# A change to a kernel

A Trainium2 kernel in raw Bass. Each change is traced through the code before it is run; then its result is given, and at the end why.

## The inputs

From the reference program:

~~~python
D_MODEL = 1024
BATCH = 1
SEQ = 512
DEPTH = 2
GRID_W = 64
CTX_LEN = 256
N_EVEN = (DEPTH + 1) // 2
N_ODD = DEPTH // 2
EPS = 1e-6
ROPE_BASE = 10000.0
RET_HEADS = 4
RET_DK = 128
RET_DV = 128
RET_CHUNK = 128
RET_QK = RET_HEADS * RET_DK
RET_VW = RET_HEADS * RET_DV
LRU_WIDTH = 512
LRU_BLOCKS = 8
LRU_BLOCK = LRU_WIDTH // LRU_BLOCKS
LRU_CONV = 4
LRU_C = 8.0
AB_SPLITS = (RET_QK, 2 * RET_QK, 2 * RET_QK + RET_VW, 2 * RET_QK + 2 * RET_VW,
             2 * RET_QK + 2 * RET_VW + LRU_WIDTH)
AB_IN = 2 * RET_QK + 2 * RET_VW + 2 * LRU_WIDTH
AB_MIX = RET_VW + LRU_WIDTH
MLA_HEADS = 16
MLA_NOPE = 64
MLA_ROPE = 32
MLA_V = 64
MLA_Q_RANK = 384
MLA_KV_RANK = 256
MLA_IN = MLA_Q_RANK + MLA_KV_RANK + MLA_ROPE
MLA_Q_BLOCK = 128
MLA_SCALE = (MLA_NOPE + MLA_ROPE) ** -0.5
MOE_GROUPS = 4
MOE_PER_GROUP = 8
MOE_EXPERTS = MOE_GROUPS * MOE_PER_GROUP
MOE_TOPK = 2
MOE_HIDDEN = 512
MOE_BLOCK = 128
kernel_name = 'hybrid_retention_rglru_mla_hmoe_dit'
~~~

The reference program's inputs, by name, type and shape:

~~~text
x: float32 [1, 512, 1024]
c: float32 [1, 1024]
ctx: float32 [1, 256, 1024]
c_ctx: float32 [1024]
ada_w: float32 [2, 1024, 6144]
ada_b: float32 [2, 6144]
norm_g: float32 [2, 2, 1024]
ab_w_in: float32 [1, 1024, 3072]
ab_w_out: float32 [1, 1024, 1024]
ret_decay_logit: float32 [1, 2, 4]
lru_conv_w: float32 [1, 4, 512]
lru_conv_b: float32 [1, 512]
lru_gate_w: float32 [1, 2, 2, 8, 64, 64]
lru_gate_b: float32 [1, 2, 2, 512]
lru_lambda: float32 [1, 2, 512]
mla_w_in: float32 [1, 1024, 672]
mla_q_norm_g: float32 [1, 384]
mla_kv_norm_g: float32 [1, 256]
mla_w_uq: float32 [1, 384, 1536]
mla_w_ukv: float32 [1, 256, 2048]
mla_w_out: float32 [1, 1024, 1024]
moe_group_w: float32 [2, 1024, 4]
moe_group_b: float32 [2, 4]
moe_expert_w: float32 [2, 1024, 32]
moe_expert_b: float32 [2, 32]
moe_w_gate: float32 [2, 32, 1024, 512]
moe_w_up: float32 [2, 32, 1024, 512]
moe_w_down: float32 [2, 32, 512, 1024]
final_norm_g: float32 [1024]
~~~

## The kernel

This version passes the check below. Parts that the changes do not touch are left out, as marked.

~~~python
import math
from contextlib import ExitStack
import numpy as np
import concourse.bass as bass
from concourse import mybir
F32 = mybir.dt.float32
I32 = mybir.dt.int32
ALU = mybir.AluOpType
ACT = mybir.ActivationFunctionType
AX = mybir.AxisListType.X
P = 128
DM = 1024
SEQ = 512
CTX = 256
TOK = CTX + SEQ
DEPTH = 2
KD = DM // P
CT = CTX // P
NT = TOK // P
# ... lines 20 to 22 left out
RH, RD = 4, 128
LW = 512
LT = LW // P
# ... lines 26 to 32 left out
G, EPG = 4, 8
E = G * EPG
HID = 512
HT_N = HID // P
CAP = P
ROUTES = G + E
BLOCKS = E + 2 * NT - 1
NONE = 4096
class Chain:
    def __init__(self, eng, sem, base=0):
        self.eng, self.sem, self.n = eng, sem, base
# ... lines 44 to 47 left out
class Scope:
    def __init__(self, nc, tag):
        self.nc, self.tag, self.stack, self.sems = nc, tag, ExitStack(), []
# ... lines 51 to 58 left out
    def sb(self, name, shape, dt=F32, side=None):
        return self.stack.enter_context(self.nc.sbuf_tensor(f"{self.tag}_{name}", shape, dt, side=side))
    def ps(self, name, shape, dt=F32):
        return self.stack.enter_context(self.nc.psum_tensor(f"{self.tag}_{name}", shape, dt))
    def sem(self, name):
        self.sems.append(self.nc.alloc_semaphore(f"{self.tag}_{name}"))
        return self.sems[-1]
# ... lines 66 to 68 left out
    V = nc.vector
# ... lines 70 to 75 left out
def constants(nc, c):
    with Scope(nc, "const") as s:
# ... lines 78 to 80 left out
        def _(pool):
            nc.gpsimd.memset(c.ident[:], 0.0).then_inc(zeroed, 1)
# ... lines 83 to 89 left out
def carve(space):
    used = [0]
    def piece(_name, shape):
        size = math.prod(shape[1:])
        part = space[:, used[0]:used[0] + size]
        used[0] += size
        if len(shape) == 3:
            return part.rearrange("p (a b) -> p a b", a=shape[1])
        if len(shape) == 4:
            return part.rearrange("p (a b c) -> p a b c", a=shape[1], b=shape[2])
        return part
    return piece
class RowNorm:
    def __init__(self, nc, c, a, s, t0, x_ready, sb):
        self.nc, self.c, self.a, self.t0, self.x_ready, self.T = nc, c, a, t0, x_ready, NT - t0
        T = self.T
        self.g = sb("ng", [P, DM])
        self.junk = sb("njunk", [P, DM])
        self.ms, self.root, self.rstd, self.tmp = (s.sb(n, [P, T]) for n in ("nms", "nroot", "nrstd", "ntmp"))
        self.eps = s.sb("neps", [P, 1])
        self.g_ready, self.eps_set, self.sq_done, self.root_done = (
            s.sem(n) for n in ("norm_g_ready", "norm_eps_set", "norm_sq_done", "norm_root_done"))
    def square(self, act, t):
        nc, col = self.nc, slice(t, t + 1)
        if t == 0:
            act.wait_ge(self.eps_set, 1)
        self.x_ready(act, t)
        nc.scalar.activation(self.junk[:], self.c.X[:, self.t0 + t, :], ACT.Square,
                             accum_out=self.ms[:, col]).then_inc(self.sq_done, 1)
        act.wait_ge(self.sq_done, t + 1)
        nc.scalar.activation(self.root[:, col], self.ms[:, col], ACT.Sqrt, scale=1.0 / DM,
                             bias=self.eps[:]).then_inc(self.root_done, 1)
    def inverse(self, dve, link, t):
        col = slice(t, t + 1)
# ... lines 124 to 188 stand in the diff
            V.memset(self.eps[:], EPS).then_inc(self.eps_set, 1)
        dve.wait_ge(self.g_ready, 16)
        dve.wait_ge(self.m_ready, 16 * len(self.streams))
        for st in self.streams:
# ... lines 193 to 235 stand in the diff
    link(V.tensor_tensor(tmp, rstd, rstd, ALU.mult))
    link(V.tensor_tensor(tmp, tmp, ms, ALU.mult))
    link(V.tensor_scalar(tmp, tmp, -0.5, 1.5, ALU.mult, ALU.add))
    link(V.tensor_tensor(rstd, rstd, tmp, ALU.mult))
# ... lines 240 to 243 left out
def load_rows(eng, c, a, ready):
    for t in range(NT):
        rows = a["ctx"][0, t * P:(t + 1) * P, :] if t < CT else a["x"][0, (t - CT) * P:(t - CT + 1) * P, :]
        eng.dma_start(c.X[:, t, :], rows).then_inc(ready[t], 16)
def ab_project(nc, c, a, k, hT, rows, u, yT, space):
    with Scope(nc, "abp") as s:
        S = 2
        RB = 3
# ... lines 252 to 255 left out
        NB = NC + 4 * LT
        NL = NB + 2 * LT
        laid = s.sb("laid", [NL, P])
# ... lines 259 to 265 left out
        RI = s.sb("ri", [P, 4 * TOK])
        R, I = ([RI[:, (2 * n + i) * TOK:(2 * n + i + 1) * TOK] for i in range(2)] for n in range(2))
# ... lines 268 to 291 left out
        scale, shift = s.sb("scale", [P, 2, KD]), s.sb("shift", [P, 2, KD])
        eps = s.sb("eps", [P, 1])
        ms, root, rstd, tmp = (s.sb(n, [P, NT]) for n in ("ms", "root", "rstd", "tmp"))
        ps = [s.ps(f"ps{i}", [P, 512]) for i in range(RB)]
# ... lines 296 to 302 left out
        w_ready = [s.sem(f"w_ready{i}") for i in range(S)]
# ... lines 304 to 339 left out
        def load_bias(eng, r, buf, ready):
            l, cols = ada_columns(r)
# ... lines 342 to 344 left out
        def _(sp):
# ... lines 346 to 349 left out
            def ada_chunk(r, kk, buf, ready):
                l, cols = ada_columns(r)
# ... lines 352 to 355 left out
            def clear_slots(b):
                lo = 0 if b >= E else P // 8
# ... lines 358 to 376 left out
            for i in range(len(groups)):
# ... lines 378 to 382 left out
                for n in range(len(ADA_AT)):
                    if ADA_AT[n] == i:
# ... lines 385 to 388 left out
                        if n % KD == KD - 1:
                            r = 1 + n // KD
                            l, cols = ada_columns(r)
# ... lines 392 to 669 left out
    def __init__(self, sync, early, gpsimd, vector, scalar, done):
        self.sync, self.early, self.gpsimd, self.vector, self.scalar, self.done = sync, early, gpsimd, vector, scalar, done
def small_tables(nc, a, k, s, lam, take, dm):
# ... lines 673 to 678 left out
        s.sem(n) for n in ("ready", "io", "e_in", "e_out", "tchain", "lg_ready", "xi_done", "dm_done", "dcols"))
# ... lines 680 to 700 left out
        link = Chain(dve, chain)
        V = nc.vector
# ... lines 703 to 720 left out
        link(V.scalar_tensor_tensor(out=k.sp[:], in0=acc[:], scalar=2.0, in1=z[:], op0=ALU.mult, op1=ALU.add))
# ... lines 722 to 729 left out
    def scalar(act):
# ... lines 731 to 735 left out
        for d in range(2):
            for h in range(RH):
                lg = k.lg[:, d * RH + h:d * RH + h + 1]
# ... lines 739 to 741 left out
def retention(nc, c, a, k, rows, qT, kT, w, w_ready, gate, gate_ready, ms):
    ORDER = (list(range(NT)), list(range(CT))[::-1] + list(range(CT, NT))[::-1])
    with Scope(nc, "ret") as s:
        vz = [s.sb(f"vz{d}", [P, RH, RD]) for d in range(2)]
        st = s.sb("st", [P, 2, NT, RH, RD])
# ... lines 747 to 822 left out
        def _(act):
            for t in range(NT):
                act.wait_ge(trq, t + 1)
                nc.scalar.copy(qT[:, :, t * P:(t + 1) * P], tq[:]).then_inc(evq, 1)
                act.wait_ge(trk, t + 1)
                nc.scalar.copy(kT[:, :, t * P:(t + 1) * P], tk[:]).then_inc(evk, 1)
            nc.scalar.activation(rows[:, 3], rows[:, 3], ACT.Silu).then_inc(tail, 1)
            for t in range(NT):
                act.wait_ge(o_done, t + 1)
                nc.scalar.copy(rows[:, 0, t, :].rearrange("p (h e) -> p h e", h=RH), op[t % 2][:]).then_inc(o_ev, 1)
        @block.vector
        def _(dve):
# ... lines 835 to 852 left out
            for t in range(NT):
                if t >= 2:
                    dve.wait_ge(o_done, t - 1)
                for d in range(2):
                    V.tensor_tensor(qx[t % 2][d][:], qT[:, :, t * P:(t + 1) * P], k.XI[:, d], ALU.mult).then_inc(qx_done, 1)
                dve.wait_ge(sc, t + 1)
                V.tensor_tensor(sT[t % 2][:], sp_[t % 2][:], k.DT[:], ALU.mult).then_inc(sc_ev, 1)
                if t >= 2:
# ... lines 861 to 867 stand in the diff
        used = carve(rows[:, 0].rearrange("p t n -> p (t n)"))
        tmp = [used(f"tmp{i}", [P, 512]) for i in range(2)]
        root, rstd, tm = (s.sb(n, [P, NT * RH]) for n in ("root", "rstd", "tm"))
        tp = [s.ps(f"tp{i}", [P, RH, P]) for i in range(2)]
        ps = [s.ps(f"ps{i}", [P, 512]) for i in range(4)]
        chain, root_done, r_done, tr, tr_ev, mm, x_done = (
# ... lines 874 to 883 stand in the diff
        def _(sp):
            norm.load(sp)
            norm.load_router(sp)
            ew.load_early(sp)
            norm.store(sp)
        @block.scalar
        def _(act):
            act.wait_ge(norm.eps_set, 1)
            nc.scalar.activation(root[:], ms[:], ACT.Sqrt, scale=1.0 / RD, bias=norm.eps[:]).then_inc(root_done, 1)
            for t in range(NT):
# ... lines 894 to 903 stand in the diff
            V = nc.vector
            V.memset(norm.eps[:], EPS).then_inc(norm.eps_set, 1)
            dve.wait_ge(root_done, 1)
            rms_rows(V, link, rstd[:], root[:], ms[:], tm[:], RD)
            for t in range(NT):
                link(V.tensor_tensor(ret[:, t].rearrange("p (h e) -> p h e", e=RD),
                                     ret[:, t].rearrange("p (h e) -> p h e", e=RD),
                                     rstd[:, t * RH:(t + 1) * RH, None].to_broadcast([P, RH, RD]), ALU.mult))
                V.tensor_tensor(ret[:, t], ret[:, t], sg[:, t], ALU.mult).then_inc(r_done, 1)
            norm.prepare(dve, eps=False)
# ... lines 914 to 930 stand in the diff
                t, half = divmod(n, 2)
                if n >= 4:
                    pe.wait_ge(x_done, n - 3)
                for j in range(RH, KD):
                    nc.tensor.matmul(ps[n % 4][:], yT[:, j - RH, t * P:(t + 1) * P], w[:, j, half * 512:(half + 1) * 512],
                                     start=(j == RH), stop=False)
            def retained(n):
                t, half = divmod(n, 2)
                pe.wait_ge(tr_ev, t + 1)
# ... lines 940 to 942 left out
                last.then_inc(mm, 1)
            pe.wait_ge(w_ready, 16)
            for n in range(4):
                recurrent(n)
            for t in range(NT):
                pe.wait_ge(r_done, t + 1)
                if t >= 2:
                    pe.wait_ge(tr_ev, t - 1)
                for h in range(RH):
                    last = nc.tensor.transpose(tp[t % 2][:, h, :], ret[:, t, h * RD:(h + 1) * RD], c.ident[:])
                last.then_inc(tr, 1)
            for t in range(NT):
                for n in (2 * t, 2 * t + 1):
# ... lines 956 to 978 stand in the diff
                     .to_broadcast([P, DM])).then_inc(ready, 16)
def ab_layer(nc, c, a, k):
    with Scope(nc, "ab") as s:
        rows = s.sb("rows", [P, 4, NT, QK])
        yT = s.sb("yT", [P, LT, TOK])
        space = s.sb("w", [P, KD * DM])
        with Scope(nc, "abh") as s2:
            u = s2.sb("u", [P, LT, U_LEN])
            ab_project(nc, c, a, k, c.hT, rows, u, yT, space)
        w = space[:].rearrange("p (k n) -> p k n", k=KD)
        gate = s.sb("gate", [P, 2, DM])
        ms = s.sb("ms", [P, NT * RH])
        w_ready = s.sem("w_ready")
        gate_ready = s.sem("gate_ready")
# ... lines 993 to 999 stand in the diff
    QD = NOPE + ROPE
    HALF = TOK // 2
    RB = 6
    with Scope(nc, "mlain") as s:
        w, wq, wkv, q = k.w_in, k.wq, k.wkv, k.q
        take = carve(k.QT[:].rearrange("p h n -> p (h n)"))
        p = take("p", [P, L, QR])
        junk = take("junk", [P, QR])
        ta, tb = (take(n, [P, AH, ROPE // 2]) for n in ("ta", "tb"))
        ka, kb = (t.rearrange("p h n -> p (h n)")[:, 0:L * ROPE // 2].rearrange("p (t n) -> p t n", t=L) for t in (ta, tb))
        krT = k.KT[:, 0, :]
        g = s.sb("g", [P, (QR + KVR) // P])
        NK = NT
        ms, root, rstd, tmp = (s.sb(n, [P, NK + L]) for n in ("ms", "root", "rstd", "tmp"))
        eps = s.sb("eps", [P, 1])
        cs = s.sb("cs", [P, 2, L, ROPE // 2])
        ps = [s.ps(f"ps{i}", [P, 512]) for i in range(RB)]
        tp = [s.ps(f"tp{i}", [P, 4, P]) for i in range(2)]
        g_ready, mm, sq, root_done, chain, rows_done, tr, tr_ev, set_, rot, kr_done = (s.sem(n) for n in (
            "g_ready", "mm", "sq", "root_done", "chain", "rows_done", "tr", "tr_ev", "set", "rot", "kr_done"))
        evs = [s.sem("ev_act"), s.sem("ev_dve")]
# ... lines 1021 to 1029 left out
        def evicted(eng, i):
            eng.wait_ge(evs[i % 2], i // 2 + 1)
        def copy_out(eng_copy, eng_scale, i, kind, x, b):
            bank = ps[i % RB]
# ... lines 1034 to 1059 left out
        def _(pe):
            wv = wkv[:].rearrange("p k (h two n) -> p k h two n", two=2, n=VD)
            def group(i):
                kind, x, b = groups[i]
                bank = ps[i % RB]
# ... lines 1065 to 1110 left out
        def _(act):
# ... lines 1112 to 1115 left out
            def square(n, rows, width):
                nc.scalar.activation(junk[:, 0:width], rows, ACT.Square, accum_out=ms[:, n:n + 1]).then_inc(sq, 1)
                act.wait_ge(sq, n + 1)
# ... lines 1119 to 1137 left out
        def _(dve):
# ... lines 1139 to 1145 left out
            def inverse(n, lo, hi, width):
                cols = slice(lo, hi)
                dve.wait_ge(root_done, n)
                rms_rows(V, link, rstd[:, cols], root[:, cols], ms[:, cols], tmp[:, cols], width)
# ... lines 1150 to 1194 left out
def attention(nc, c, a, k):
    L = NT - CT
# ... lines 1197 to 1200 left out
    R = 3
    QN = 2 * P
    KEYS = (1, 2, 2, 1)
    with Scope(nc, "att") as s:
# ... lines 1205 to 1211 left out
        tp = [s.ps(f"tp{i}", [P, 3, P]) for i in range(2)]
        pv = [s.ps(f"pv{i}", [P, 512]) for i in range(2)]
        sc_done, mx, ex, inv_done, scaled, tr, ev_a, ev_d, pv_done, o_done = (
# ... lines 1215 to 1266 left out
        def _(act):
            def evict(n):
# ... lines 1269 to 1271 left out
                nc.scalar.copy(place(n)[:, 0:3, :], tp[0][:]).then_inc(ev_a, 1)
            def output(g):
                j, half = GROUPS[g]
                act.wait_ge(pv_done, g + 1)
                nc.scalar.copy(k.QT[:, j, half * QN:(half + 1) * QN], pv[g % 2][:, 0:QN]).then_inc(o_done, 1)
            for n in range(N):
                act.wait_ge(mx, n + 1)
                if n >= R:
                    act.wait_ge(tr, 2 * (n - R) + 2)
                nc.scalar.activation(pr[n % R].rearrange("p (b m) -> p b m", b=2), sc[n % 2][:, :, 0:HALF], ACT.Exp, bias=nmax[:, n % R:n % R + 1],
                                     accum_out=tot[:, n % R:n % R + 1]).then_inc(ex, 1)
# ... lines 1283 to 1290 left out
        def _(dve):
            V = nc.vector
            def maximum(n):
                dve.wait_ge(sc_done, n + 1)
                if n >= R:
                    dve.wait_ge(ex, n - R + 1)
                V.tensor_reduce(nmax[:, n % R:n % R + 1], sc[n % 2][:, :, 0:HALF], mybir.AxisListType.XY,
                                ALU.max, negate=True).then_inc(mx, 1)
            def scale(n):
                i = slice(n % R, n % R + 1)
                dve.wait_ge(ex, n + 1)
                V.reciprocal(inv[:, i], tot[:, i]).then_inc(inv_done, 1)
                dve.wait_ge(inv_done, n + 1)
                V.tensor_scalar(pr[n % R], pr[n % R], inv[:, i], None, ALU.mult).then_inc(scaled, 1)
            def evict(n):
# ... lines 1306 to 1308 left out
                V.tensor_copy(place(n)[:, 3:6, :], tp[1][:]).then_inc(ev_d, 1)
# ... lines 1310 to 1317 left out
def mla_output(nc, c, a, k, ew):
    L = NT - CT
    with Scope(nc, "mlao") as s:
        w = k.wo
        oT = k.QT[:, 0:KD, :]
        tmp = [k.cqT[:, i, :] for i in range(2)]
        ps = [s.ps(f"ps{i}", [P, 512]) for i in range(4)]
# ... lines 1325 to 1333 stand in the diff
            norm.load(sp)
            norm.load_router(sp)
            ew.load_early(sp)
            norm.store(sp)
        @block.tensor
        def _(pe):
            pe.wait_ge(k.wo_ready, 16)
            for n in range(2 * L):
                t, half = divmod(n, 2)
                if n >= 4:
                    pe.wait_ge(x_done, n - 3)
                for j in range(KD):
# ... lines 1346 to 1382 stand in the diff
    k.KT = k.held.sb("KT", [P, AH, TOK], side="right")
    k.cqT = s.sb("cqT", [P, QR // P, SEQ])
    k.ckT = s.sb("ckT", [P, KVR // P, TOK])
    k.V = k.held.sb("V", [P, NT, AH * VD], side="right")
# ... lines 1387 to 1394 left out
def mla_layer(nc, c, a, k):
    L = NT - CT
    with Scope(nc, "mlak") as s:
        k.gate = s.sb("gate", [P, 1, DM])
# ... lines 1399 to 1405 left out
        with Scope(nc, "mlawo") as s1:
# ... lines 1407 to 1409 left out
            ew = ExpertWeights(nc, a, 1, [("g", 0), ("u", 0), ("d", 0), ("g", 1)])
            mla_output(nc, c, a, k, ew)
    return ew
class Routing:
    def __init__(self, gpsimd, tensor, vector, listed):
        self.gpsimd, self.tensor, self.vector, self.listed = gpsimd, tensor, vector, listed
def routing(nc, c, layer, t0, r, s, take, take_low, banks):
    T = NT - t0
    OVB = T * 2 - 1
    STEPS = T - 1
    NB = E + OVB
# ... lines 1421 to 1425 left out
    both = take("both", [P, T, E])
# ... lines 1427 to 1442 left out
    lps = banks[2][:, 0:NB]
    io_ready, limit_set, m_done, pos_done, chain, hots_done, list_done, listed = (
        s.sem(n) for n in ("io_ready", "limit_set", "m_done", "pos_done", "rchain", "hots_done", "list_done", "listed"))
    def gpsimd(pool):
        def index(out, pattern, base, mult=0):
# ... lines 1448 to 1476 left out
    def vector(dve):
        link = Chain(dve, chain)
        V = nc.vector
# ... lines 1480 to 1493 left out
        link(V.scalar_tensor_tensor(out=e8[3], in0=e8[1], scalar=-1e30, in1=e8[0], op0=ALU.mult, op1=ALU.add))
# ... lines 1495 to 1498 left out
        V.tensor_tensor(both.rearrange("p t e -> p (t e)"), pick[:, 0, :], pick[:, 1, :], ALU.add).then_inc(m_done, 1)
# ... lines 1500 to 1518 left out
        link(V.scalar_tensor_tensor(out=starts, in0=starts, scalar=float(E - 1), in1=ioE,
                                    op0=ALU.add, op1=ALU.subtract))
        of_expert(starts, start)
        link(V.scalar_tensor_tensor(out=blk, in0=nb, scalar=0.0, in1=start, op0=ALU.is_gt, op1=ALU.mult))
# ... lines 1523 to 1530 left out
        link(V.scalar_tensor_tensor(out=row, in0=nb, scalar=-float(CAP), in1=pos, op0=ALU.mult, op1=ALU.add))
        for k in range(2):
            half = slice(k * T, (k + 1) * T)
            V.tensor_tensor(row_hot[:, half, :], iop[:, None, :].to_broadcast([P, T, P]),
                            row[:, half, None].to_broadcast([P, T, P]), ALU.is_equal).then_inc(hots_done, 1)
        link(V.scalar_tensor_tensor(out=r.slot[:, 0:2 * T], in0=blk, scalar=float(CAP), in1=row,
                                    op0=ALU.mult, op1=ALU.add))
# ... lines 1538 to 1545 left out
        V.tensor_scalar(r.tok[:, 0:NB], lps, float(NONE), limit[:, 0:1], ALU.add, ALU.min).then_inc(listed, 1)
    return Routing(gpsimd, tensor, vector, listed)
SLOTS = 3
class ExpertWeights:
    def __init__(self, nc, a, layer, early):
        self.a, self.layer, self.early = a, layer, early
        self.scope = Scope(nc, f"moew{layer}").__enter__()
# ... lines 1553 to 1558 stand in the diff
            shape = [P, HT_N, DM] if kind == "d" else [P, KD, HID]
            self.buf[kind, q] = self.scope.sb(f"w{kind}{q}", shape, side="right")
    def place_rest(self):
        self.rest = [(kind, q) for q in range(SLOTS) for kind in "gud" if (kind, q) not in self.early]
        self.place(self.rest)
        self.g, self.u, self.d = ([self.buf[kind, q] for q in range(SLOTS)] for kind in "gud")
    def load(self, sp, kind, e, q):
        if kind == "d":
            src = self.a["moe_w_down"][self.layer].rearrange("e (k p two) n -> e p k (two n)", p=P, two=2)[bass.ds(e, 1)]
# ... lines 1568 to 1579 left out
class Further:
    def __init__(self, sync, gpsimd, tensor, scalar, vector):
        self.sync, self.gpsimd, self.tensor, self.scalar, self.vector = sync, gpsimd, tensor, scalar, vector
def further_blocks(nc, c, a, layer, t0, r, s, buf, before):
    T = NT - t0
    OVB = T * 2 - 1
    wg, wu, wd, idx, spare, xg, xT, sg, h, hT, y, xps, gps, ups, hps, yps = buf
    w_ready, idx_done, x_ready, xtr, xt, gu, sg_done, h_done, htr, ht, down, y_done, stored = (
        s.sem(n) for n in ("m_w_ready", "m_idx_done", "m_x_ready", "m_xtr", "m_xt", "m_gu", "m_sg_done", "m_h_done",
                           "m_htr", "m_ht", "m_down", "m_y_done", "m_stored"))
# ... lines 1590 to 1595 left out
    def sync(sp):
        num = asked(sp)
        with sp.If(num > 0):
            before.weights(sp)
            with sp.Fori(0, OVB) as b:
                with sp.If(b < num):
                    e = sp.value_load(r.more[0:1, bass.ds(b, 1)], min_val=0, max_val=E - 1)
                    sp.dma_start(wg[:], wg_e[bass.ds(e, 1)].rearrange("o p k n -> (o p) k n")).then_inc(w_ready, 16)
                    sp.dma_start(wu[:], wu_e[bass.ds(e, 1)].rearrange("o p k n -> (o p) k n")).then_inc(w_ready, 16)
                    sp.dma_start(wd[:], wd_e[bass.ds(e, 1)].rearrange("o p k n -> (o p) k n")).then_inc(w_ready, 16)
                    sp.wait_ge(y_done, b + 1)
                    sp.dma_start(ys[bass.ds(b + E, 1)].rearrange("o p n -> (o p) n"), y[:]).then_inc(stored, 16)
# ... lines 1608 to 1654 left out
    def vector(dve):
        num = asked(dve)
        with dve.If(num > 0):
            before.stores(dve)
            with dve.Fori(0, OVB) as b:
                with dve.If(b < num):
# ... lines 1661 to 1664 left out
                    nc.vector.tensor_tensor(h[:], sg[:], ups[:], ALU.mult).then_inc(h_done, 1)
                    dve.wait_ge(htr, b + 1)
                    nc.vector.tensor_copy(hT[:], hps[:]).then_inc(ht, 1)
# ... lines 1668 to 1671 left out
class Before:
    def __init__(self, weights, rows, stores):
        self.weights, self.rows, self.stores = weights, rows, stores
def experts(nc, c, a, layer, t0, r, w):
    with Scope(nc, f"exp{layer}") as s:
        S = len(w.g)
# ... lines 1678 to 1683 left out
        spare = s.sb("spare", [1, 1])
# ... lines 1685 to 1690 left out
        hT = take("hT", [P, HT_N, P])
# ... lines 1692 to 1697 left out
        route = routing(nc, c, layer, t0, r, s, carve(space[:, S * DM:]), carve(y_space[:]),
                        (gps, ups, hps[:].rearrange("p k n -> p (k n)"), yps[1][:]))
        x_ready = [s.sem(f"x_ready{i}") for i in range(S)]
        y_free = [s.sem(f"y_free{i}") for i in range(S)]
        (gu_used, d_used, idx_done, xg_set, xg_free, xt_act, xt_dve, xtr, sg_done, h_done, htr, ht_done,
# ... lines 1703 to 1708 stand in the diff
        def all_turned(pool):
            pool.wait_ge(xtr, E)
        def all_stored(dve):
            dve.wait_ge(y_free[0], 16 * (len(range(0, E, S)) + 1))
        more = further_blocks(nc, c, a, layer, t0, r, s,
                              (w.g[0], w.u[0], w.d[0], idx[0], spare, xg[0], xT, sg, h, hT, y[0], xps, gps, ups, hps, yps),
# ... lines 1715 to 1743 left out
        def sized(eng, rows, work):
            with eng.If(rows > H):
                work(P)
            with eng.Else():
                with eng.If(rows > Q):
                    work(H)
                with eng.Else():
# ... lines 1751 to 1756 stand in the diff
            w.load(sp, *w.rest[-1], S - 1)
            def gate_up(n, q):
                sp.wait_ge(gu_used, n + 1)
# ... lines 1760 to 1776 left out
        def _(pool):
            route.gpsimd(pool)
            nc.gpsimd.memset(spare[:], 0.0)
# ... lines 1780 to 1785 stand in the diff
                    nc.gpsimd.indirect_dma_start(xg[q][0:rows, :], None, c.h_rows[:, :],
                                                 bass.IndirectOffsetOnAxis(index[0:rows], 0), bounds_check=TOK - 1,
                                                 oob_is_err=False).then_inc(x_ready[q], 16)
                by_rows(pool, n, work)
            def turn(n, q):
# ... lines 1791 to 1793 left out
                nc.gpsimd.tensor_tensor(spare[:], spare[:], spare[:], ALU.add)
# ... lines 1795 to 1805 left out
        def _(pe):
            route.tensor(pe)
            pe.wait_ge(route.listed, 1)
            def x_transposes(n, q, i):
                pe.wait_ge(x_ready[q], i * 16 + 16)
# ... lines 1811 to 1815 left out
            def up(n, q, i, rows):
# ... lines 1817 to 1820 left out
                pe.wait_ge(h_done, n + 1)
# ... lines 1822 to 1995 left out
def combine(nc, c, a, layer, t0, r, prefetch=None):
    T = NT - t0
# ... lines 1998 to 2001 left out
        weighed, x_done, chain = s.sem("weighed"), s.sem("x_done"), s.sem("chain")
        gate = s.sb("gate", [P, 1 if t0 else 2, DM])
# ... lines 2004 to 2007 left out
        norm = FinalNorm(nc, c, a, s, t0, tile_done)
# ... lines 2009 to 2074 left out
    T = NT
    layer = 0
# ... lines 2077 to 2080 left out
        gate = s.sb("gate", [P, 2, DM])
        gs, ex = s.sb("gs", [P, T]), s.sb("ex", [P, T])
        turn = [s.sb(f"turn{i}", [P, P]) for i in range(2)]
        laid = s.sb("laid", [5 * KD, P])
        cols = s.sb("cols", [P, 5, KD])
        tp = [s.ps(f"tp{i}", [P, 4, P]) for i in range(4)]
# ... lines 2087 to 2093 left out
        norm = RowNorm(nc, c, a, s, 0, lambda eng, t: eng.wait_ge(x_done, t + 1), s.sb)
# ... lines 2095 to 2171 left out
            def inverse(t):
                col = slice(t, t + 1)
                dve.wait_ge(norm.root_done, t + 1)
                V.reciprocal(norm.rstd[:, col], norm.root[:, col]).then_inc(inverted, 1)
# ... lines 2176 to 2255 left out
    def __init__(self, nc, c, a, s, t0, x_ready):
        super().__init__(nc, c, a, s, t0, x_ready, s.sb)
        self.o = s.sb("o", [P, self.T, DM])
        self.o_done, self.stored = s.sem("o_done"), s.sem("stored")
# ... lines 2260 to 2270 left out
    def scale(self, dve, link, t):
        self.inverse(dve, link, t)
        self.nc.vector.scalar_tensor_tensor(out=self.o[:, t, :], in0=self.c.X[:, self.t0 + t, :],
                                            scalar=self.rstd[:, t:t + 1], in1=self.g[:],
                                            op0=ALU.mult, op1=ALU.mult).then_inc(self.o_done, 1)
    def shift(self, pool, t):
        pass
    transpose = first_half = shift
    def second_half(self, eng, t, copy):
        pass
# ... lines 2281 to 2283 left out
    c.mods = nc.dram_tensor("mods", (2, DEPTH, 6 * DM), F32, kind="Internal").ap()
    c.h_rows = nc.dram_tensor("h_rows", (TOK, DM), F32, kind="Internal").ap()
# ... lines 2286 to 2288 left out
        c.X = s.sb("X", [P, NT, DM])
        c.hT = s.sb("hT", [P, KD, TOK])
        c.lg = s.sb("lg", [P, NT, ROUTES])
        c.ident, c.ones, c.before = (s.sb(n, [P, P]) for n in ("ident", "ones", "before"))
        c.x_ready = s.sem("x_ready")
# ... lines 2294 to 2296 left out
            k.sp = s1.sb("sp", [P, 2 * RH + 2 * LT])
            k.lg = s1.sb("lg", [P, 2 * RH])
            k.zeta, k.dec = s1.sb("zeta", [P, 2, RH]), s1.sb("dec", [P, 2, RH])
            k.XI = s1.sb("XI", [P, 2, RH, P])
            k.DT = s1.sb("DT", [P, RH, P])
# ... lines 2302 to 2324 left out
        both = np.stack([np.cos(ang), np.sin(ang)]).astype(np.float32)
# ... lines 2326 to 2342 left out
~~~

## The check

Each version is built for the chip and then run in the instruction-level simulator with its race detector on. The run must end, and the outputs must be finite and agree with the reference within bounds. A version can fail by a data race, a semaphore race, a deadlock, NaN or inf, wrong values, a read of memory that it has not written, or a refusal by the build. The simulator fills memory that was never written with NaN and refuses most reads of bytes that still belong to an earlier tile. The race detector takes semaphore waits and drains, with what follows from them, as order. Queue order serves between TensorE's matmuls and transposes, except in the row-tile case below; on another engine it does not order a compute instruction's write after an earlier compute instruction's read, whatever the distance. It also counts as data races, when nothing orders them, two engines on one PSUM bank and 32-partition quadrant, reads included; two matmuls from different row tiles of one tiling mode into one bank and quadrant; and two Pool instructions in which different Q7 cores both read or both write the same 16 partitions, the cores being counted from each operand's start partition. A wait on an engine's compute instruction covers its earlier compute instructions. Most reads of SBUF or PSUM bytes last written under another tensor's name are refused, padding included.

## Change 1, to the kernel above

~~~diff
--- before.py
+++ after.py
@@ -124,65 +124,101 @@
         dve.wait_ge(self.root_done, t + 1)
         refined_rsqrt(self.nc, link, self.rstd[:, col], self.root[:, col], self.ms[:, col], self.tmp[:, col])
 class NormModulate(RowNorm):
-    def __init__(self, nc, c, a, s, layer, sub, t0, x_ready, h_out=None, sb=None, hT_free=None,
-                 pairs=1, logits=None):
-        sb = sb or s.sb
-        super().__init__(nc, c, a, s, t0, x_ready, sb)
-        self.layer, self.sub, self.h_out, self.hT_free = layer, sub, h_out, hT_free
-        self.HB = 2
+    def __init__(self, nc, c, a, s, layer, sub, t0, x_half, h_out, h_stored, sb, logits, side):
+        super().__init__(nc, c, a, s, t0, lambda eng, t: x_half(eng, t, 1), sb)
+        self.layer, self.sub, self.h_out, self.x_half, self.h_stored = layer, sub, h_out, x_half, h_stored
+        self.HB = len(h_stored)
         self.streams = range(1 if t0 else 2)
-        self.mb = sb("nmb", [P, len(self.streams), 2, DM])
+        S = len(self.streams)
+        self.mb = sb("nmb", [P, S, 2, DM])
         self.h = sb("nh", [P, self.HB, DM])
-        self.pairs = pairs
-        self.tp = [s.ps(f"ntp{i}", [P, 4, P]) for i in range(2 * pairs)]
-        if logits is not None:
-            self.lps = logits
-            self.rw = sb("nrw", [P, KD, ROUTES])
-            self.rb = sb("nrb", [P, ROUTES])
-            self.rw_ready, self.lg_done, self.lg_out = (s.sem(n) for n in ("rw_ready", "lg_done", "lg_out"))
-        self.m_ready, self.m_done, self.scaled, self.h_done, self.tr_done, self.ev_act, self.ev_dve = (
-            s.sem(n) for n in ("norm_m_ready", "norm_m_done", "norm_scaled", "norm_h_done", "norm_tr_done", "norm_ev_act", "norm_ev_dve"))
-        self.h_stored = [s.sem(f"norm_h_stored{i}") for i in range(self.HB)]
+        self.tp = [s.ps(f"ntp{i}", [P, 4, P]) for i in range(2)]
+        self.lps, self.side = logits, side
+        self.rw = sb("nrw", [P, KD, ROUTES])
+        self.rws = sb("nrws", [P, S, KD, ROUTES])
+        self.rb = sb("nrb", [P, ROUTES])
+        self.rbs = sb("nrbs", [P, S, ROUTES])
+        self.laid = sb("nlaid", [P, P])
+        self.cols = sb("ncols", [P, 2 * S + 1, KD])
+        (self.m_ready, self.m_done, self.scaled, self.h_done, self.tr_done, self.ev_act, self.ev_dve, self.rw_ready,
+         self.laid_ready, self.cols_tr, self.cols_set, self.spread, self.shift_done, self.rws_set, self.lg_done,
+         self.lg_out) = (s.sem(n) for n in (
+             "norm_m_ready", "norm_m_done", "norm_scaled", "norm_h_done", "norm_tr_done", "norm_ev_act", "norm_ev_dve",
+             "rw_ready", "norm_laid_ready", "norm_cols_tr", "norm_cols_set", "norm_spread", "norm_shift_done",
+             "norm_rws_set", "lg_done", "lg_out"))
+    def stream(self, t):
+        return 1 if self.t0 + t < CT else 0
     def load(self, sp):
-        self.load_gains(sp)
-        self.load_shift_scale(sp)
-    def load_gains(self, sp):
-        sp.dma_start(self.g[:], self.a["norm_g"][self.layer, self.sub:self.sub + 1, :]
+        mods, layer, lo = self.c.mods, self.layer, self.sub * 3 * DM
+        for st in self.streams:
+            sp.dma_start(self.laid[2 * st * KD:(2 * st + 2) * KD, :],
+                         mods[st, layer, lo:lo + 2 * DM].rearrange("(k p) -> k p", p=P)).then_inc(self.laid_ready, 16)
+        S = len(self.streams)
+        sp.dma_start(self.laid[2 * S * KD:(2 * S + 1) * KD, :],
+                     self.a["norm_g"][layer, self.sub].rearrange("(k p) -> k p", p=P)).then_inc(self.laid_ready, 16)
+        sp.dma_start(self.g[:], self.a["norm_g"][layer, self.sub:self.sub + 1, :]
                      .to_broadcast([P, DM])).then_inc(self.g_ready, 16)
-    def load_shift_scale(self, sp):
         for st in self.streams:
             sp.dma_start(self.mb[:, st].rearrange("p r n -> p (r n)"),
-                         self.c.mods[st, self.layer:self.layer + 1, self.sub * 3 * DM:(self.sub * 3 + 2) * DM]
-                         .to_broadcast([P, 2 * DM])).then_inc(self.m_ready, 16)
+                         mods[st, layer:layer + 1, lo:lo + 2 * DM].to_broadcast([P, 2 * DM])).then_inc(self.m_ready, 16)
     def load_router(self, sp):
         a, layer = self.a, self.layer
         sp.dma_start(self.rw[:, :, 0:G], a["moe_group_w"][layer].rearrange("(k p) n -> p k n", p=P)).then_inc(self.rw_ready, 16)
         sp.dma_start(self.rw[:, :, G:], a["moe_expert_w"][layer].rearrange("(k p) n -> p k n", p=P)).then_inc(self.rw_ready, 16)
         sp.dma_start(self.rb[:, 0:G], a["moe_group_b"][layer:layer + 1, :].to_broadcast([P, G])).then_inc(self.rw_ready, 16)
         sp.dma_start(self.rb[:, G:], a["moe_expert_b"][layer:layer + 1, :].to_broadcast([P, E])).then_inc(self.rw_ready, 16)
+    def turn_columns(self, pe):
+        R = (2 * len(self.streams) + 1) * KD
+        pe.wait_ge(self.laid_ready, 16 * (len(self.streams) + 1))
+        self.nc.tensor.transpose(self.side[:, 0:R], self.laid[0:R, :], self.c.ident[0:R, 0:R]).then_inc(self.cols_tr, 1)
+    def router_columns(self, dve):
+        V, S = self.nc.vector, len(self.streams)
+        dve.wait_ge(self.cols_tr, 1)
+        V.tensor_copy(self.cols[:].rearrange("p a k -> p (a k)"), self.side[:, 0:(2 * S + 1) * KD]).then_inc(self.cols_set, 1)
+        dve.wait_ge(self.cols_set, 1)
+        for st in self.streams:
+            V.scalar_tensor_tensor(out=self.cols[:, 2 * st + 1, :], in0=self.cols[:, 2 * st + 1, :], scalar=1.0,
+                                   in1=self.cols[:, 2 * S, :], op0=ALU.add, op1=ALU.mult).then_inc(self.cols_set, 1)
+            V.tensor_copy(self.h[:, st, :].rearrange("p (k n) -> p k n", k=KD),
+                          self.cols[:, 2 * st, :, None].to_broadcast([P, KD, P])).then_inc(self.spread, 1)
+        dve.wait_ge(self.cols_set, 1 + S)
+        dve.wait_ge(self.rw_ready, 64)
+        for st in self.streams:
+            V.tensor_tensor(self.rws[:, st], self.rw[:], self.cols[:, 2 * st + 1, :, None].to_broadcast([P, KD, ROUTES]),
+                            ALU.mult).then_inc(self.rws_set, 1)
+    def shift_rows(self, pe):
+        S = len(self.streams)
+        pe.wait_ge(self.spread, S)
+        pe.wait_ge(self.rw_ready, 64)
+        for st in self.streams:
+            for k in range(KD):
+                last = self.nc.tensor.matmul(self.side[:, st * ROUTES:(st + 1) * ROUTES], self.h[:, st, k * P:(k + 1) * P],
+                                             self.rw[:, k, :], start=(k == 0), stop=(k == KD - 1))
+            last.then_inc(self.shift_done, 1)
+    def router_bias(self, dve):
+        S = len(self.streams)
+        dve.wait_ge(self.shift_done, S)
+        self.nc.vector.tensor_tensor(self.rbs[:], self.side[:, 0:S * ROUTES].rearrange("p (s n) -> p s n", s=S),
+                                     self.rb[:, None, :].to_broadcast([P, S, ROUTES]), ALU.add).then_inc(self.rws_set, 1)
+        dve.wait_ge(self.rws_set, S + 1)
     def logits(self, pe, t):
-        if t == 0:
-            pe.wait_ge(self.rw_ready, 64)
-        pe.wait_ge(self.ev_act, t + 1)
-        pe.wait_ge(self.ev_dve, t + 1)
-        for k in range(KD):
-            last = self.nc.tensor.matmul(self.lps[:, t, :], self.c.hT[:, k, t * P:(t + 1) * P], self.rw[:, k, :],
-                                         start=(k == 0), stop=(k == KD - 1))
+        st = self.stream(t)
+        pe.wait_ge(self.rws_set, len(self.streams))
+        for half in range(2):
+            pe.wait_ge(self.ev_dve if half else self.ev_act, t + 1)
+            for k in range(4 * half, 4 * half + 4):
+                last = self.nc.tensor.matmul(self.lps[:, t, :], self.c.hT[:, k, t * P:(t + 1) * P], self.rws[:, st, k, :],
+                                             start=(k == 0), stop=(k == KD - 1))
         last.then_inc(self.lg_done, 1)
-    def logits_out(self, dve):
-        dve.wait_ge(self.rw_ready, 64)
-        dve.wait_ge(self.lg_done, self.T)
-        self.nc.vector.tensor_tensor(self.c.lg[:, 0:self.T, :], self.lps,
-                                     self.rb[:, None, :].to_broadcast([P, self.T, ROUTES]), ALU.add).then_inc(self.lg_out, 1)
+    def logits_out(self, dve, t):
+        dve.wait_ge(self.lg_done, t + 1)
+        self.nc.vector.scalar_tensor_tensor(out=self.c.lg[:, t, :], in0=self.lps[:, t, :], scalar=self.rstd[:, t:t + 1],
+                                            in1=self.rbs[:, self.stream(t), :], op0=ALU.mult, op1=ALU.add).then_inc(self.lg_out, 1)
     def store(self, sp):
-        if self.h_out is None:
-            return
         for t in range(self.T):
             sp.wait_ge(self.h_done, t + 1)
             sp.dma_start(self.h_out[(self.t0 + t) * P:(self.t0 + t + 1) * P, :],
                          self.h[:, t % self.HB, :]).then_inc(self.h_stored[t % self.HB], 16)
-        for i in range(self.HB):
-            sp.wait_ge(self.h_stored[i], 16 * (self.T // self.HB))
     def prepare(self, dve, eps=True):
         V = self.nc.vector
         if eps:
@@ -193,43 +229,32 @@
             V.scalar_tensor_tensor(out=self.mb[:, st, 1, :], in0=self.mb[:, st, 1, :], scalar=1.0,
                                    in1=self.g[:], op0=ALU.add, op1=ALU.mult).then_inc(self.m_done, 1)
         dve.wait_ge(self.m_done, len(self.streams))
-    def scale(self, dve, link, t):
-        self.inverse(dve, link, t)
-        st = 1 if self.t0 + t < CT else 0
+    def scale(self, dve, t):
         if t >= self.HB:
-            dve.wait_ge(self.tr_done, 2 * (t - self.HB) + 2)
-            if self.h_out is not None:
-                dve.wait_ge(self.h_stored[t % self.HB], 16 * (t // self.HB))
+            dve.wait_ge(self.h_stored[t % self.HB], 16 * (t // self.HB))
         self.nc.vector.scalar_tensor_tensor(out=self.h[:, t % self.HB, :], in0=self.c.X[:, self.t0 + t, :],
-                                            scalar=self.rstd[:, t:t + 1], in1=self.mb[:, st, 1, :],
+                                            scalar=self.rstd[:, t:t + 1], in1=self.mb[:, self.stream(t), 1, :],
                                             op0=ALU.mult, op1=ALU.mult).then_inc(self.scaled, 1)
-    def shift(self, pool, t):
-        st = 1 if self.t0 + t < CT else 0
-        pool.wait_ge(self.scaled, t + 1)
+    def shift(self, eng, add, t):
+        eng.wait_ge(self.scaled, t + 1)
         h = self.h[:, t % self.HB, :]
-        self.nc.gpsimd.tensor_add(h, h, self.mb[:, st, 0, :]).then_inc(self.h_done, 1)
-    def bank(self, t, half):
-        return self.tp[2 * (t % self.pairs) + half]
+        add(h, h, self.mb[:, self.stream(t), 0, :], ALU.add).then_inc(self.h_done, 1)
     def transpose(self, pe, t):
-        pe.wait_ge(self.h_done, t + 1)
         for half in range(2):
-            if t >= self.pairs:
-                pe.wait_ge(self.ev_dve if half else self.ev_act, t - self.pairs + 1)
+            self.x_half(pe, t, half)
+            if t >= 1:
+                pe.wait_ge(self.ev_dve if half else self.ev_act, t)
             for j in range(4):
                 k = 4 * half + j
-                last = self.nc.tensor.transpose(self.bank(t, half)[:, j, :], self.h[:, t % self.HB, k * P:(k + 1) * P],
+                last = self.nc.tensor.transpose(self.tp[half][:, j, :], self.c.X[:, self.t0 + t, k * P:(k + 1) * P],
                                                 self.c.ident[:])
             last.then_inc(self.tr_done, 1)
     def first_half(self, act, t):
-        if t == 0 and self.hT_free:
-            self.hT_free(act)
         act.wait_ge(self.tr_done, 2 * t + 1)
-        self.nc.scalar.copy(self.c.hT[:, 0:4, t * P:(t + 1) * P], self.bank(t, 0)[:]).then_inc(self.ev_act, 1)
-    def second_half(self, eng, t, copy=None):
-        if t == 0 and self.hT_free:
-            self.hT_free(eng)
-        eng.wait_ge(self.tr_done, 2 * t + 2)
-        (copy or self.nc.vector.tensor_copy)(self.c.hT[:, 4:8, t * P:(t + 1) * P], self.bank(t, 1)[:]).then_inc(self.ev_dve, 1)
+        self.nc.scalar.copy(self.c.hT[:, 0:4, t * P:(t + 1) * P], self.tp[0][:]).then_inc(self.ev_act, 1)
+    def second_half(self, dve, t):
+        dve.wait_ge(self.tr_done, 2 * t + 2)
+        self.nc.vector.tensor_copy(self.c.hT[:, 4:8, t * P:(t + 1) * P], self.tp[1][:]).then_inc(self.ev_dve, 1)
 def rms_rows(V, link, rstd, root, ms, tmp, width):
     link(V.reciprocal(rstd, root))
     link(V.tensor_scalar(ms, ms, 1.0 / width, EPS, ALU.mult, ALU.add))
@@ -861,7 +886,7 @@
                     sum_squares(t - 2)
             for t in range(NT - 2, NT):
                 sum_squares(t)
-def ab_output(nc, c, a, gate, rows, yT, w, w_ready, ms, ew):
+def ab_output(nc, c, a, k, gate, rows, yT, w, w_ready, ms, ew):
     with Scope(nc, "abo") as s:
         rT = rows[:, 2].rearrange("p t n -> p (t n)").rearrange("p (h n) -> p h n", h=RH)
         sg = rows[:, 3]
@@ -874,10 +899,13 @@
             s.sem(n) for n in ("chain", "root_done", "r_done", "tr", "tr_ev", "mm", "x_done"))
         logits = tp[0][:].rearrange("p h n -> p (h n)")[:, 0:NT * ROUTES].rearrange("p (t n) -> p t n", t=NT)
         spare = carve(rows[:, 1].rearrange("p t n -> p (t n)"))
-        homes = {"nh": spare, "ng": spare, "njunk": used}
-        norm = NormModulate(nc, c, a, s, 0, 1, 0, lambda eng, t: eng.wait_ge(x_done, 2 * t + 2), c.h_rows,
-                            lambda name, shape: homes.get(name, s.sb)(name, shape),
-                            logits=logits)
+        over_xi = carve(k.XI[:].rearrange("p d h n -> p (d h n)"))
+        over_dt = carve(k.DT[:].rearrange("p h n -> p (h n)"))
+        homes = {"nh": spare, "ng": spare, "njunk": used, "nrw": over_xi, "nrws": over_xi, "nlaid": over_xi,
+                 "nrb": over_dt, "nrbs": over_dt, "ncols": over_dt}
+        norm = NormModulate(nc, c, a, s, 0, 1, 0, lambda eng, t, half: eng.wait_ge(x_done, 2 * t + half + 1), c.h_rows,
+                            ew.h_stored, lambda name, shape: homes.get(name, s.sb)(name, shape), logits,
+                            tp[1][:].rearrange("p h n -> p (h n)"))
         block = s.block()
         ret = rows[:, 0]
         @block.sync
@@ -894,10 +922,11 @@
                 act.wait_ge(tr, t + 1)
                 nc.scalar.copy(rT[:, :, t * P:(t + 1) * P], tp[t % 2][:]).then_inc(tr_ev, 1)
             for t in range(NT):
-                norm.square(act, t)
                 if t >= 1:
                     norm.first_half(act, t - 1)
-            norm.first_half(act, NT - 1)
+                if t + 1 == NT:
+                    norm.first_half(act, t)
+                norm.square(act, t)
         @block.vector
         def _(dve):
             link = Chain(dve, chain)
@@ -914,17 +943,26 @@
             dve.wait_ge(c.x_ready, 16 * NT)
             for t in range(NT):
                 if t >= 1:
-                    norm.scale(dve, link, t - 1)
-                add_gated(nc, dve, link, c, gate, t, 0, ps, tmp, mm, x_done)
+                    norm.inverse(dve, link, t - 1)
+                    norm.scale(dve, t - 1)
+                add_gated(nc, dve, link, c, gate, t, 0, ps, tmp, mm, x_done, 0)
                 if t >= 1:
                     norm.second_half(dve, t - 1)
-            norm.scale(dve, link, NT - 1)
+                add_gated(nc, dve, link, c, gate, t, 0, ps, tmp, mm, x_done, 1)
+                if t == 0:
+                    norm.router_columns(dve)
+                    norm.router_bias(dve)
+                if t >= 1:
+                    norm.logits_out(dve, t - 1)
             norm.second_half(dve, NT - 1)
-            norm.logits_out(dve)
+            norm.inverse(dve, link, NT - 1)
+            norm.logits_out(dve, NT - 1)
+            norm.scale(dve, NT - 1)
+            norm.shift(dve, V.tensor_tensor, NT - 1)
         @block.gpsimd
         def _(pool):
-            for t in range(NT):
-                norm.shift(pool, t)
+            for t in range(NT - 1):
+                norm.shift(pool, nc.gpsimd.tensor_tensor, t)
         @block.tensor
         def _(pe):
             def recurrent(n):
@@ -956,23 +994,23 @@
                     if n >= 4:
                         recurrent(n)
                     retained(n)
+                    if n % 2 == 0 and t >= 1:
+                        norm.transpose(pe, t - 1)
+                if t == 0:
+                    pe.wait_ge(tr_ev, NT)
+                    norm.turn_columns(pe)
+                    norm.shift_rows(pe)
                 if t >= 1:
-                    norm.transpose(pe, t - 1)
-                if t == 2:
-                    pe.wait_ge(tr_ev, NT)
-                if t >= 2:
-                    norm.logits(pe, t - 2)
-            norm.logits(pe, NT - 2)
+                    norm.logits(pe, t - 1)
             norm.transpose(pe, NT - 1)
             norm.logits(pe, NT - 1)
-def add_gated(nc, dve, link, c, gate, t, t0, ps, tmp, mm, x_done):
+def add_gated(nc, dve, link, c, gate, t, t0, ps, tmp, mm, x_done, half):
     st = 1 if t0 + t < CT else 0
-    for half in range(2):
-        n = 2 * t + half
-        cols = slice(half * 512, (half + 1) * 512)
-        dve.wait_ge(mm, n + 1)
-        link(nc.vector.tensor_tensor(tmp[n % 2][:], ps[n % len(ps)][:], gate[:, st, cols], ALU.mult))
-        nc.vector.tensor_tensor(c.X[:, t0 + t, cols], c.X[:, t0 + t, cols], tmp[n % 2][:], ALU.add).then_inc(x_done, 1)
+    n = 2 * t + half
+    cols = slice(half * 512, (half + 1) * 512)
+    dve.wait_ge(mm, n + 1)
+    link(nc.vector.tensor_tensor(tmp[n % 2][:], ps[n % len(ps)][:], gate[:, st, cols], ALU.mult))
+    nc.vector.tensor_tensor(c.X[:, t0 + t, cols], c.X[:, t0 + t, cols], tmp[n % 2][:], ALU.add).then_inc(x_done, 1)
 def load_gates(sp, c, gate, ready, layer, sub, streams):
     for st in range(streams):
         sp.dma_start(gate[:, st], c.mods[st, layer:layer + 1, (sub * 3 + 2) * DM:(sub * 3 + 3) * DM]
@@ -993,7 +1031,7 @@
         qT, kT = c.hT[:, 0:RH, :], c.hT[:, RH:2 * RH, :]
         retention(nc, c, a, k, rows, qT, kT, w, w_ready, gate, gate_ready, ms)
         ew = ExpertWeights(nc, a, 0, [("g", 0), ("u", 0)])
-        ab_output(nc, c, a, gate, rows, yT, w, w_ready, ms, ew)
+        ab_output(nc, c, a, k, gate, rows, yT, w, w_ready, ms, ew)
     return ew
 def mla_inputs(nc, c, a, hT, k):
     L = NT - CT
@@ -1325,9 +1363,11 @@
         mm, x_done, chain = (s.sem(n) for n in ("mm", "x_done", "chain"))
         logits = s.ps("logits", [P, L, ROUTES])[:]
         spare = carve(k.QT[:, AH // 2:].rearrange("p h n -> p (h n)"))
-        norm = NormModulate(nc, c, a, s, 1, 1, CT, lambda eng, t: eng.wait_ge(x_done, 2 * t + 2), c.h_rows,
-                            lambda name, shape: spare(name, shape) if name in ("nmb", "nh") else s.sb(name, shape),
-                            logits=logits)
+        small = carve(k.ckT[:].rearrange("p a n -> p (a n)"))
+        homes = {"nmb": spare, "nh": spare, "nrws": small, "nlaid": small, "nrbs": small, "ncols": small}
+        side = s.ps("side", [P, 512])
+        norm = NormModulate(nc, c, a, s, 1, 1, CT, lambda eng, t, half: eng.wait_ge(x_done, 2 * t + half + 1), c.h_rows,
+                            ew.h_stored, lambda name, shape: homes.get(name, s.sb)(name, shape), logits, side[:])
         block = s.block()
         @block.sync
         def _(sp):
@@ -1346,37 +1386,49 @@
                     last = nc.tensor.matmul(ps[n % 4][:], oT[:, j, t * P:(t + 1) * P], w[:, j, half * 512:(half + 1) * 512],
                                             start=(j == 0), stop=(j == KD - 1))
                 last.then_inc(mm, 1)
+                if half == 0 and t >= 1:
+                    norm.transpose(pe, t - 1)
+                if n == 1:
+                    norm.turn_columns(pe)
+                    norm.shift_rows(pe)
                 if half and t >= 1:
-                    norm.transpose(pe, t - 1)
-                if half and t >= 2:
-                    norm.logits(pe, t - 2)
-            norm.logits(pe, L - 2)
+                    norm.logits(pe, t - 1)
             norm.transpose(pe, L - 1)
             norm.logits(pe, L - 1)
         @block.scalar
         def _(act):
             for t in range(L):
-                norm.square(act, t)
                 if t >= 1:
                     norm.first_half(act, t - 1)
-            norm.first_half(act, L - 1)
+                if t + 1 == L:
+                    norm.first_half(act, t)
+                norm.square(act, t)
         @block.vector
         def _(dve):
             link = Chain(dve, chain)
             norm.prepare(dve)
             for t in range(L):
                 if t >= 1:
-                    norm.scale(dve, link, t - 1)
-                add_gated(nc, dve, link, c, k.gate, t, CT, ps, tmp, mm, x_done)
+                    norm.inverse(dve, link, t - 1)
+                    norm.scale(dve, t - 1)
+                add_gated(nc, dve, link, c, k.gate, t, CT, ps, tmp, mm, x_done, 0)
                 if t >= 1:
                     norm.second_half(dve, t - 1)
-            norm.scale(dve, link, L - 1)
+                add_gated(nc, dve, link, c, k.gate, t, CT, ps, tmp, mm, x_done, 1)
+                if t == 0:
+                    norm.router_columns(dve)
+                    norm.router_bias(dve)
+                if t >= 1:
+                    norm.logits_out(dve, t - 1)
             norm.second_half(dve, L - 1)
-            norm.logits_out(dve)
+            norm.inverse(dve, link, L - 1)
+            norm.logits_out(dve, L - 1)
+            norm.scale(dve, L - 1)
+            norm.shift(dve, nc.vector.tensor_tensor, L - 1)
         @block.gpsimd
         def _(pool):
-            for t in range(L):
-                norm.shift(pool, t)
+            for t in range(L - 1):
+                norm.shift(pool, nc.gpsimd.tensor_tensor, t)
 def mla_buffers(s):
     k = Box()
     k.held = Scope(s.nc, "mlakv").__enter__()
@@ -1553,6 +1605,7 @@
         self.buf = {}
         self.gu_ready = [self.scope.sem(f"gu_ready{i}") for i in range(SLOTS)]
         self.d_ready = [self.scope.sem(f"d_ready{i}") for i in range(SLOTS)]
+        self.h_stored = [self.scope.sem(f"h_stored{i}") for i in range(2)]
         self.place(early)
     def place(self, pieces):
         for kind, q in pieces:
@@ -1703,6 +1756,9 @@
          y_act, y_dve) = (s.sem(n) for n in (
              "gu_used", "d_used", "idx_done", "xg_set", "xg_free", "xt_act", "xt_dve", "xtr", "sg_done",
              "h_done", "htr", "ht_done", "y_act", "y_dve"))
+        def rows_stored(eng):
+            for stored in w.h_stored:
+                eng.wait_ge(stored, 16 * ((NT - t0) // 2))
         def all_used(sp):
             sp.wait_ge(gu_used, E)
             sp.wait_ge(d_used, E)
@@ -1751,6 +1807,7 @@
                     work(Q)
         @block.sync
         def _(sp):
+            rows_stored(sp)
             for kind, q in w.rest[:-1]:
                 w.load(sp, kind, q, q)
             sp.wait_ge(x_ready[0], 16)
@@ -1780,6 +1837,7 @@
             for x in xg:
                 nc.gpsimd.memset(x, 0.0).then_inc(xg_set, 1)
             pool.wait_ge(xg_set, S)
+            rows_stored(pool)
             pool.wait_ge(route.listed, 1)
             def gather(n, q, index):
                 def work(rows):
~~~

### Trace

1. The hunks in diff order:
   - `NormModulate`: new `rws`, `rbs`, `laid`, `cols`. Router logits now come from raw `c.X` transposes and scaled router weights. `logits` waits per half, and `logits_out` runs per tile.
   - `store`: its closing `h_stored` waits are removed. `scale` loses its `tr_done` wait.
   - `ab_output`: `nrw`, `nrws`, `nlaid` go over `k.XI`, and `nrb`, `nrbs`, `ncols` over `k.DT`. `lps` is in `tp[0]` and `side` in `tp[1]`. ACT, DVE, Pool and PE orders change, and the last shift moves to DVE.
   - `add_gated`: one half per call.
   - `mla_output`: the same, with a `side` bank and `k.ckT` as space.
   - `ExpertWeights`: two `h_stored` semaphores. `experts`: `rows_stored` on SP and Pool.

2. Sizes. `k.XI` has 2·4·128 = 1024 floats and takes 288 + 576 + 128 = 992. `k.DT` has 512 and takes 36 + 72 + 40 = 148. In MLA, `nmb` 2048 + `nh` 2048 fill 8·512 = 4096 of the upper half of `QT`, and `small` takes 288 + 128 + 36 + 24 = 476 of 1536. PSUM in `mla_output` is 4 + 1 + 1 + 2 = 8 banks, and in `ab_output` 4 + 2 + 2 = 8. These fit.

3. Is `laid` written before it is read? For S = 2, rows 0–15, 16–31 and 32–39 are loaded, with three increments of 16. `turn_columns` waits 48 and reads rows 0:40. The output `[128, 40]` matches the identity `[40, 40]`. For S = 1 it is 24 rows and 32. Closed by `laid_ready`.

4. Is `side` shared safely? PE transposes and raises `cols_tr`, and DVE copies after that wait. PE then writes `side` again after `spread` reaches S, whose increments follow the copy on DVE. DVE reads again after `shift_done` S. The two shift groups run one after the other, so the second `start` clears bits of a finished group and leaves its data. Every turn has a wait.

5. Is the arithmetic kept? `cols[:, 2*st+1]` becomes (scale + 1)·g, and `rws` is `rw` times it per contraction row. The shift product uses the broadcast shift column as stationary operand, so each output row is shift·rw. `rstd` multiplies the raw product and `rbs` is added: the same logits as before, in fp32.

6. Does any engine block for ever? At t = 0 PE does `retained(0)`, `retained(1)`, then the columns, and DVE reaches `router_columns` after x_done 2. At a middle t, DVE needs root t, which ACT gives after `first_half(t-2)`; its transposes on PE wait x_done 2t-2, already passed. At the end, PE `transpose(5)` needs x_done 12, ACT turns tile 5 before `square(5)`, and DVE `second_half(5)` precedes `inverse`. No cycle appears.

7. Do the unfinished stores harm later blocks? `rows_stored` waits 16·(6//2) = 48, or 32 in MLA, matching three or two stores per slot. SP waits before the remaining weight loads, Pool before the gathers. Pool's `xg` memsets and the routing writes come earlier, but the lines that place those buffers are left out, so no finding rests there.

8. `scale` writes `h` slot 0 at t = 0 after `shift_rows` read it on PE: DVE has waited `shift_done` in `router_bias`. From t = 2 the wait `h_stored[t % 2]` at `16 * (t // self.HB)` covers the DMA's read, and PE no longer reads `h` for transposes. Held.

9. `lps` is one bank: six tiles of 36 floats in `tp[0]`. Previously DVE read it once, after all logits. Now `logits_out(dve, t - 1)` reads it in DVE trip t while PE goes on to `logits(t)`. Is that PE write ordered after the read?
   - DVE in trip 1 runs add half 0 (x_done 3), `second_half(0)` (ev_dve 1), add half 1 (x_done 4), then `logits_out(0)`.
   - PE in trip 2 runs `recurrent(4)` (x_done 1), `transpose(1)` (x_done 3 and 4, ev_act 1, ev_dve 1), `recurrent(5)` (x_done 2), then `logits(1)`.
   - `logits(1)` waits rws_set 2, then for half 0 only `self.ev_act` at 2. Its k = 0..3 matmuls write `lps[:, 1, :]` there. `ev_dve` 2, which follows `logits_out(0)` on DVE, is waited only before k = 4.

10. Could the ev_act wait carry the order? `first_half(1)` on ACT waits tr_done 3 and follows `square(1)`, which waits x_done 4. x_done 4 precedes `logits_out(0)`, and ACT waits on no later DVE step. Thus PE's first four matmuls and DVE's read of the same bank, all quadrants, have no order between them. The Trainium skill's PSUM page says that a TensorE write and a VectorE read in one bank and quadrant collide even at disjoint columns.

11. The last trip is alike: `logits(5)` half 0 depends on x_done 12 and ev_act 6, while `logits_out(4)` comes after x_done 12. MLA repeats it with its own `logits` bank.

12. `h_done` now has two sources: Pool for t = 0..4 and DVE for t = 5. SP's wait for 5 before storing tile 4 can be met by four Pool increments plus DVE's. Does anything put Pool's `shift(4)` before DVE's `shift(5)`? `scale(5)` waits `h_stored[1]` at 32, which is the store of tile 3 and needs h_done 4 only. Pool's fifth increment stays unordered with DVE's: a second fault, a semaphore race, and tile 4 could be stored before its shift.

13. Weighing: step 10's bank conflict stands on every schedule as an unordered pair and is reached at tile 1 of layer 0. The `h_done` ambiguity arises only with the last tile of that block. Values, space and progress look sound. The forecast is a data race on the logits bank, with a semaphore race as the next likeliest report.

Verdict before the run: it fails with a data race (chance of passing: 4 in 100).

### Result

The version failed with a data race.

~~~text
PsumBankConflict: PSUM bank conflict (core 0): PE WRITE(abo_tp0) and the earlier DVE READ(abo_tp0) both use PSUM bank 0, partitions 0-31, and nothing orders them: the earlier instruction is DVE instruction #273 and engine PE is only synchronized with DVE instructions through #272.
Prior Instruction I-2445 : DVE TensorScalarPtr wait:S[abo_lg_done]>=1 out=[dt.float32@all_lg_set:[[216, 128], [1, 36]]] in=[dt.float32@abo_tp0_set:[[512, 128], [1, 36]], dt.float32@abo_nrstd_set:[[6, 128], [1, 1]], dt.float32@tables_DT_set+72:[[512, 128], [1, 36]]] op0=AluOpType.mult reverse0=False op1=AluOpType.add reverse1=False apply_transpose=False is_tensor_scalar_addr=False is_scalar_tensor_tensor=True is_tensor_tensor_scan=False negate_second_output=False  update:S[abo_lg_out]++1
Current Instruction I-2735 :  PE Matmult wait:S[abo_norm_ev_act]>=2 out=[dt.float32@abo_tp0_set+36:[[512, 128], [1, 36]]] in=[dt.float32@tables_XI_set+576:[[1024, 128], [1, 36]], dt.float32@all_hT_set+128:[[6144, 128], [1, 128]]] start_tensor_calc=True stop_tensor_calc=False tile_size=(128, 128) tile_position=(0, 0) 
~~~

## Trying a fix

Steps 9 and 10 found it: DVE #273 (I-2445) is `logits_out(0)`, and I-2735, at `abo_tp0` offset 36 and waiting `ev_act` 2, is `logits(1)`'s first half. PE must wait `lg_out`. Step 12's `h_done` race is mended too, in both outputs.

~~~diff
--- before.py
+++ after.py
@@ -205,4 +205,6 @@
         st = self.stream(t)
         pe.wait_ge(self.rws_set, len(self.streams))
+        if t >= 1:
+            pe.wait_ge(self.lg_out, t)
         for half in range(2):
             pe.wait_ge(self.ev_dve if half else self.ev_act, t + 1)
@@ -959,4 +961,5 @@
             norm.logits_out(dve, NT - 1)
             norm.scale(dve, NT - 1)
+            dve.wait_ge(norm.h_done, NT - 1)
             norm.shift(dve, V.tensor_tensor, NT - 1)
         @block.gpsimd
@@ -1425,4 +1428,5 @@
             norm.logits_out(dve, L - 1)
             norm.scale(dve, L - 1)
+            dve.wait_ge(norm.h_done, L - 1)
             norm.shift(dve, nc.vector.tensor_tensor, L - 1)
         @block.gpsimd
~~~

`lg_out` t puts every DVE read of the logits bank before `logits(t)`; that read needs only `lg_done` t and earlier products, so no cycle forms. DVE's last `h_done` increment now follows Pool's NT - 1 or L - 1, whose `scaled` counts are already given. No space is added. The main risk is a hidden fault where later expert buffers, placed by left-out lines, meet the unfinished row stores. Chance of passing: 80 in 100.

The patched version passed the check.

The pass confirms that the order added is enough; it tests no hunk alone and was not on a chip. It cures the bank fault and gives up the overlap of `logits(t)`'s first half with the previous read. "PE must wait `lg_out`": waiting `ev_dve` before k = 0 would serve too. "needs only `lg_done` t and earlier products": DVE's path to it also waits `root_done`, `tr_done` and, from `scale(2)`, `h_stored`.

## Why change 1 failed

The rule goes by bank and quadrant, in the check and on the Trainium skill's PSUM page. The former kernel read the logits bank once, after `lg_done` reached `self.T`, and no router matmul followed. A chip could be harmed: that page says an overlapping TensorE write and VectorE read raise an error and can return wrong data. No run shows whether the two overlap there.

The trace in hindsight. Steps 9 and 10 decided it and hold. The first result settles that pair only. Step 11's last trip and MLA case follow by the same count, but no run reported them.

Step 12's `h_done` fault was not reported either. DVE's last increment followed neither SP's wait for Pool's last one nor that Pool increment; the patched version puts it after the Pool increment.

Step 7 leaves the `xg` placement open because its lines are left out, and step 2's `8·512` rests on a `QT` shape that is not printed.

To carry over. When a single read of a PSUM bank after all its matmuls is split into reads per tile, check that what PE has waited for before the first matmul of each later tile covers the previous tile's read, whatever columns of that bank and quadrant the matmul writes. A wait placed only before the second half of the accumulation is too late.
